# A change to a kernel

A Trainium2 kernel in raw Bass. Each change is traced through the code before it is run; then its result is given, and at the end why.

## The inputs

From the reference program:

~~~python
D_MODEL = 1024
BATCH = 1
SEQ = 256
DEPTH = 2
N_A_LAYERS = DEPTH // 2
N_B_LAYERS = DEPTH - N_A_LAYERS
EPS = 1e-6
PLE_DIM = 256
D_FF = ((8 * D_MODEL // 3 + 255) // 256) * 256
A_KEY_DIM = 128
A_HEADS = D_MODEL // A_KEY_DIM
A_VAL_DIM = D_MODEL // A_HEADS
A_WIDTH = A_HEADS * A_KEY_DIM
A_CHUNK = 64
B_HEADS = 16
B_NOPE = 128
B_ROPE = 64
B_VDIM = 128
B_Q_LORA = 512
B_KV_LORA = 256
Q_BLOCK = 128
ROPE_THETA = 10000.0
CHUNK = 64
NORM_EPS = 1e-6
SB_HEADS = 8
SB_HEAD_DIM = 64
SB_WIDTH = SB_HEADS * SB_HEAD_DIM
POOL_WINDOWS = (2, 4, 8, 16)
POOL_GROUPS = len(POOL_WINDOWS)
POOL_WIDTH = D_MODEL - SB_WIDTH
POOL_GROUP_DIM = POOL_WIDTH // POOL_GROUPS
EVEN_IN_WIDTH = 3 * SB_WIDTH + POOL_WIDTH
EVEN_MIX_WIDTH = SB_WIDTH + POOL_WIDTH
GLA_HEADS = 4
GLA_KEY_WIDTH = D_MODEL // 2
GLA_VALUE_WIDTH = D_MODEL
GLA_KEY_DIM = GLA_KEY_WIDTH // GLA_HEADS
GLA_VALUE_DIM = GLA_VALUE_WIDTH // GLA_HEADS
GLA_GATE_RANK = 16
GLA_TAU = 16.0
FFN_HIDDEN = 2816
CONV_WIDTH = 3
def setup_inputs(seed=0):
    out = dict(first_inputs(seed))
    for name, value in second_inputs(seed + 1).items():
        if name != "x":
            out[name + "_2"] = value
    return out
def setup_inputs(seed=0):
    import zlib
    import numpy as np
    out = dict(_drawn_inputs(seed))
    spreads = {}
    factors = {'a_out_gain': 3.8,
     'kv_norm_in': 8.0,
     'kv_latent_norm': 8.0,
     'b_q_norm': 8.0,
     'mix_norm_even_2': 3.008,
     'sb_q_gain_2': 8.0,
     'sb_k_gain_2': 8.0,
     'mix_norm_odd_2': 3.156,
     'gla_b_a_2': 8.0,
     'gla_o_gain_2': 6.632,
     'ffn_norm_2': 2.941,
     'ffn_conv_b_2': 5.959}
    for name, (base, spread) in spreads.items():
        noise = np.random.default_rng([zlib.crc32(name.encode()), seed]).standard_normal(out[name].shape)
        drawn = base * np.exp(spread * noise) if base else spread * noise
        out[name] = __import__('jax').numpy.asarray(drawn.astype(out[name].dtype))
    for name, factor in factors.items():
        out[name] = (out[name] * factor).astype(out[name].dtype)
    return out
~~~

## The kernel

This version passes the check below. Parts that the changes do not touch are left out, as marked.

~~~python
import numpy as np
from contextlib import ExitStack
import concourse.bass as bass
from concourse import mybir
F32 = mybir.dt.float32
F32R = mybir.dt.float32r
I32 = mybir.dt.int32
ALU = mybir.AluOpType
ACT = mybir.ActivationFunctionType
AX = mybir.AxisListType
P = 128
SEQ = 256
TB = SEQ // P
# ... lines 14 to 18 left out
A_HEADS = 8
# ... lines 20 to 23 left out
GLA_HEADS = 4
# ... lines 25 to 32 left out
LEVELS = 7
# ... lines 34 to 42 left out
def segments(phases):
    segs = {}
    def add(name, n, per, T, tiles):
        segs[name] = Segment(name, n, per, T, tiles)
    behind_latents = {b[1] for a, b in zip(phases, phases[1:]) if a[0] == "kv" and b[0] == "ffn"}
    def ffn(name, w_in, w_out):
# ... lines 49 to 51 left out
            return [(w_out, 2 * j + k, n * P) for k in range(2) for n in range(KD)]
        opening = (4, 8) if name == phases[0][1] or name in behind_latents else (2, 16)
# ... lines 54 to 63 stand in the diff
        t = [("a_w_in", k, c * D + h * P) for k in range(KD) for c in (1, 0)]
        return t + [("a_w_in", k, c * D + h * P) for c in (3, 2) for k in range(KD)]
# ... lines 66 to 79 left out
    for ph in phases:
        kind, name = ph[0], ph[1]
        if kind in ("ffn", "conv"):
# ... lines 83 to 89 stand in the diff
            add(name + ".gate", 1, 4, 16, lambda i, w=ph[2]: [(f"ple_w_gate.{w}", k, (2 * m + n) * P)
                                                              for m in range(4) for k in range(KD) for n in range(2)])
        elif kind == "kv":
            add(name, 1, 2, 12, lambda i: [("kv_w_down", k, c) for k in range(KD) for c in (0, P, (256, 256))])
# ... lines 94 to 138 left out
EXP_LN_SET = "natural_log_exp_and_others"
def build(nc, weights, xT, pT, positions, params, pool_w, w_a2, consts, level_mask, out, phases=PHASES):
    segs, n_units = segments(phases)
# ... lines 142 to 144 left out
    for ph in phases:
        if ph[1] in same_norm:
# ... lines 147 to 155 left out
    with ExitStack() as ctx:
# ... lines 157 to 182 left out
        h_val = sb("h_val", [P, 2, SEQ])
# ... lines 184 to 186 left out
        work = sb("work", [P, 10880])
# ... lines 188 to 198 left out
        mask8 = sb("mask8", [P, 8, P], I32)
# ... lines 200 to 203 left out
        wk = ctx.enter_context(nc.psum_tensor("wk", [P, 4, 512], F32))
# ... lines 205 to 219 left out
        def param(name, col=0, n=1):
            c0 = PARAMS[name][0]
            if type(col) is int:
                return par[:, c0 + col:c0 + col + n]
            return par[:, bass.ds(col + c0, n)]
# ... lines 225 to 234 left out
        def round_unit(act, seg, i, k):
            slot, turn = stream_at(seg, i, k)
            act.wait_ge(S(f"raw_landed{slot}"), turn * 16 + 16)
            need(act, "unit_used", seg.unit(i, k) - SLOTS + 1)
            n = seg.cols(k)
            nc.scalar.activation(w_hi[slot][:, 0:n], raw[slot][:, 0:n], ACT.Copy).then_inc(S("hi_ready"), 1)
        def round_next(act, seg, i, k):
            if type(i) is int:
                u = seg.unit(i, k) + SLOTS
                if u < n_units:
                    round_unit(act, *order[u])
            elif k + SLOTS < seg.per:
# ... lines 247 to 253 stand in the diff
            v.wait_ge(S("hi_ready"), seg.unit(i, k) + 1)
            nc.vector.tensor_tensor(w_lo[slot][:, 0:n], raw[slot][:, 0:n], w_hi[slot][:, 0:n].bitcast(F32),
                                    ALU.subtract).then_inc(S(f"lo_ready{slot}"), 1)
        def unit_done(eng, seg, i, k):
            eng.wait_ge(S("unit_used"), seg.unit(i, k) + 1)
        def use_tiles(pe, seg, i, first, handlers, signal=None, at_tile=None, wide=1):
            n_real = len(seg.tiles(0))
            for n, handler in enumerate(handlers):
                k, at = divmod(first + n * wide, seg.T)
                slot, turn = stream_at(seg, i, k)
                if at == 0:
                    pe.wait_ge(S(f"lo_ready{slot}"), turn + 1)
# ... lines 266 to 280 left out
        def token_tile(dst_of, a_hi, a_lo, start=False):
            def go(hi, lo):
                for b in range(TB):
                    tok = slice(b * P, b * P + P)
# ... lines 285 to 289 left out
        def out_tiles(n_k):
            return [channel_tile(acc[:, n // 2, n % 2 * SEQ:n % 2 * SEQ + SEQ], h_hi[:, k, :], h_lo[:, k, :])
                    for k in range(n_k) for n in range(KD)]
# ... lines 293 to 382 left out
        def act_rstd_behind_final(act, name):
            nf, nn = norm_index["final"], norm_index[name]
            act.wait_ge(S("mean"), nn + 1)
# ... lines 386 to 421 left out
        def act_rstd(act, name):
# ... lines 423 to 428 stand in the diff
            nc.scalar.activation(ln_ms[:, :], bank[:, 0:SEQ], ACT.Ln, bias=eps[:, :]).then_inc(S("ln_mean"), 1)
            nc.scalar.activation(ln_tok[:, :], bank[:, SEQ:SEQ + 2 * TB], ACT.Ln, bias=eps[:, :]).then_inc(S("ln_mean"), 1)
# ... lines 431 to 433 left out
        def dve_rstd(v, name):
            if behind_final(name):
                dve_rstd_behind_final(v, name)
            v.wait_ge(S("rstd_ready"), 2 * norm_index[name] + 2)
        def dve_norm(v, name, update=None):
# ... lines 439 to 451 left out
            for other in same_norm:
                if same_norm[other] == name:
                    for k in range(KD):
# ... lines 455 to 460 stand in the diff
            v.wait_ge(S("squares"), nn + 1)
# ... lines 462 to 466 left out
            nc.vector.tensor_reduce(norm_sum(name)[0], squares.rearrange("p k t -> p t k"), AX.X, ALU.add).then_inc(S("sumsq"), 1)
        def pe_mean(pe, name):
# ... lines 469 to 471 left out
            total, bank = norm_sum(name)
# ... lines 473 to 479 left out
            last.then_inc(S("mean"), 1)
# ... lines 481 to 484 left out
        for ph in phases:
# ... lines 486 to 499 left out
        def pe_ffn(pe, name):
            first, loop, last = ffn_segs(name)
            n0 = ffn_index[name] * NJ
            xs_hi, xs_lo = x_of(name)
            def up(seg, i, j, opening=False):
                for half in range(2):
                    need(pe, "up_read", 2 * (n0 + j) - 1 + half)
                    hs = []
                    for k in range(KD):
                        for n in range(2):
                            bank = wk[:, half + 2 if opening and name in same_norm else half, :]
# ... lines 511 to 550 left out
        def act_ffn(act, name, conv):
# ... lines 552 to 554 left out
            def group(j):
                if conv:
                    for half in range(2):
# ... lines 558 to 560 left out
                        for n in range(2):
                            tile = j * 2 + (22 * half + n)
                            col = (tile + 44 * conv_index[name]) * 4
                            nc.scalar.activation(cv[half][:, n, :], src[:, n, 2:258], ACT.Identity, scale=param("conv", col + 2),
                                                 bias=param("conv", col + 3)).then_inc(S("conv_last"), 1)
# ... lines 566 to 593 left out
            def body(j):
                round_next(act, loop, j, 0)
                round_next(act, loop, j, 1)
                group(j + 1)
                hidden(j + 1, loop.unit(j, 3), j + (ffn_index[name] * (NJ - 1) + 1))
                round_next(act, loop, j, 2)
# ... lines 600 to 602 left out
        def dve_ffn(v, name, conv):
# ... lines 604 to 607 left out
            def group(seg, i, j, ahead=()):
                bank = banks[2:4] if seg is first and name in same_norm else banks[0:2]
# ... lines 610 to 616 left out
                nc.vector.tensor_tensor(ff_gate[:, :, o:o + SEQ], bank[0], over_tokens(rstd[:, :], 2), ALU.mult).then_inc(S("up_read"), 1)
# ... lines 618 to 624 left out
                nc.vector.tensor_tensor(ff_up[:, :, o:o + SEQ], bank[1], over_tokens(rstd[:, :], 2), ALU.mult).then_inc(S("up_read"), 1)
# ... lines 626 to 629 left out
                if conv:
                    for half in range(2):
                        src = (ff_gate, ff_up)[half]
                        for n in range(2):
# ... lines 634 to 637 left out
                            nc.vector.scalar_tensor_tensor(cv[2 + half][:, n, :], src[:, n, 1:257], param("conv", col + 1),
                                                           cv[half][:, n, :], ALU.mult, ALU.add).then_inc(S("conv_one"), 1)
# ... lines 640 to 643 left out
                        for n in range(2):
                            col = (j * 2 + (22 * half + n) + 44 * conv_index[name]) * 4
                            v.wait_ge(S("conv_one"), 4 * (c0 + j) + 2 * half + n + 1)
                            nc.vector.scalar_tensor_tensor(cv[4 + half][:, n, :], src[:, n, 0:256], param("conv", col),
                                                           cv[2 + half][:, n, :], ALU.mult, ALU.add).then_inc(S("conv_two"), 1)
# ... lines 649 to 657 left out
                nc.vector.tensor_tensor(h_val[:, :, :], ff_act, cv[5] if conv else ff_up[:, :, 0:SEQ], ALU.mult).then_inc(S("h_ready"), 1)
                for k in range(2):
                    v.wait_ge(S("h_hi_ready"), 2 * (n0 + j) + (k + 1))
                    nc.vector.tensor_tensor(h_lo[:, k, :], h_val[:, k, :], h_hi[:, k, :].bitcast(F32), ALU.subtract).then_inc(S("h_lo_ready"), 1)
# ... lines 662 to 677 left out
        class Steps:
            def __init__(self, sem, *names):
                self.sem, self.names = sem, names
            def done(self, ins, name):
                assert name in self.names
                ins.then_inc(S(self.sem), 1)
            def after(self, eng, i, name):
                need(eng, self.sem, i * len(self.names) + (self.names.index(name) + 1))
        def scan(out_, decay, add, first=0.0):
            return nc.vector.tensor_tensor_scan(out_, decay, add, first, ALU.mult, ALU.add)
        def mul(out_, a, b):
            return nc.vector.tensor_tensor(out_, a, b, ALU.mult)
# ... lines 690 to 696 left out
        def tiles(ap, n):
# ... lines 698 to 715 stand in the diff
                x_lo_ready(pe, name, k)
                use_tiles(pe, seg[0], seg[1], each * k, handlers[each * k:each * k + each])
        def side_by_side(*hs):
            return [h for group in zip(*hs) for h in group]
        def x_tiles(dst, start, tokens=False):
            if tokens:
                return [token_tile(dst, x_hi[:, k, :], x_lo[:, k, :], start and k == 0) for k in range(KD)]
            return [channel_tile(dst, x_hi[:, k, :], x_lo[:, k, :], start and k == 0) for k in range(KD)]
        hg_f, hg_r, hg_q, hg_k, hg_lf, hg_b, hg_ex, hg_qt, hg_kt, hg_st, hg_v, hg_g, hg_sg, hg_sq, hg_ln, hg_rms, hg_n = take(
            256, 512, 256, 256, 256, 256, 2048, 2048, 2048, 384, 256, 256, 256, 256, 256, 256, 256)
# ... lines 726 to 731 stand in the diff
        HG_A_OUT_GATE = Steps("hgrn_gate_sigmoid", "sigmoid")
        HG_A_SQUARE = Steps("hgrn_square", "square")
        HG_A_OUT = Steps("hgrn_act_out", "ln", "rms", "hi")
# ... lines 735 to 741 stand in the diff
        def halves(ap, m):
            view = ap.rearrange("p (n h m) -> p n h m", h=2, m=m)
            return view[:, :, 0, :], view[:, :, 1, :]
# ... lines 745 to 817 stand in the diff
            proj0, proj1, loop, out0, out1 = mixer_segs("hgrn")
            def rms(i):
                HG_P_MEAN.after(act, i, "mean")
                HG_A_OUT.done(nc.scalar.activation(hg_ln, wk[:, 3, 0:SEQ], ACT.Ln, bias=eps[:, :]), "ln")
                HG_A_OUT.after(act, i, "ln")
                HG_A_OUT.done(nc.scalar.activation(hg_rms, hg_ln, ACT.Exp, scale=-0.5), "rms")
            def sigmoids(i):
                HG_V_PREP.after(act, i, "f")
                HG_A_GATES.done(nc.scalar.activation(hg_r[:, 0:SEQ], hg_f, ACT.Sigmoid), "f")
# ... lines 827 to 833 stand in the diff
                HG_A_GATES.after(act, i, "f")
                HG_A_GATES.done(nc.scalar.activation(hg_lf, hg_r[:, 0:SEQ], ACT.Ln, scale=one_lb[:, h], bias=lb[:, h]), "log_f")
            def decays(i):
                HG_V_PREP.after(act, i, "diff")
                HG_A_GATES.done(nc.scalar.activation(hg_ex, hg_diff, ACT.Exp), "decays")
            def square(i):
                HG_P_O.after(act, i, "o")
                HG_A_SQUARE.done(nc.scalar.activation(hg_sq, wk[:, 2, 0:SEQ], ACT.Square), "square")
            def hi(i):
# ... lines 843 to 852 stand in the diff
                decays(i + 1)
# ... lines 854 to 859 stand in the diff
            HG_A_0.done(nc.scalar.activation(small[:, 16:24], small[:, 32:40], ACT.Exp), "e0")
            HG_A_0.done(nc.scalar.activation(small[:, 24:32], small[:, 40:48], ACT.Exp), "e1")
# ... lines 862 to 867 stand in the diff
            decays(0)
# ... lines 869 to 874 stand in the diff
            square(0)
            round_next(act, proj1, 0, 2)
# ... lines 877 to 892 stand in the diff
                if type(i) is int and i == 0:
                    v.wait_ge(S("mean"), norm_index["hgrn"] + 1)
                else:
                    v.wait_ge(S("hgrn_f_q_done"), i)
# ... lines 897 to 908 stand in the diff
                    lower, upper = halves(hg_b, m)
                    last = lower[:, :, m - 1:m].to_broadcast([P, P // m, m])
                    c = slice(level * P, level * P + P)
# ... lines 912 to 916 left out
            def scaled(i):
                HG_A_GATES.after(v, i, "decays")
                for level in range(LEVELS + 1):
# ... lines 920 to 925 left out
                    last = mul(kt_low, k_low, hg_ex[:, c].rearrange("p (n m) -> p n m", m=m))
                HG_V_PREP.done(last, "scaled")
            def value_gate(i):
                for b in range(TB):
                    last = nc.vector.tensor_scalar(hg_v[:, b * P:b * P + P], wk[:, 1, SEQ + b * P:SEQ + b * P + P],
# ... lines 931 to 981 stand in the diff
            HG_V_0.done(nc.vector.reciprocal(small[:, 56:64], small[:, 48:56]), "recip")
            HG_V_0.after(v, 0, "recip")
            HG_V_0.done(mul(lb, small[:, 16:24], small[:, 56:64]), "lb")
# ... lines 985 to 1008 stand in the diff
            top = small[:, 48:56]
# ... lines 1010 to 1019 left out
        def pe_ple(pe, name):
            inp, gate, p0 = segs[name + ".in"], segs[name + ".gate"], ple_index[name]
# ... lines 1022 to 1039 left out
        def act_ple(act, name):
            inp, gate, p0 = segs[name + ".in"], segs[name + ".gate"], ple_index[name]
# ... lines 1042 to 1059 left out
        def dve_ple(v, name):
            gate, p0 = segs[name + ".gate"], ple_index[name]
# ... lines 1062 to 1067 left out
                PL_V.done(nc.vector.tensor_tensor(tiles(pl_gate, 2), tiles(acc[:, i, :], 2), over_tokens(rstd[:, :], 2), ALU.mult), "scaled")
# ... lines 1069 to 1078 left out
        _, la_sq, la_ln, la_rms, la_n, kr_in, kr_a, kr_b = take(1600, 1024, 256, 256, 1024, 256, 256, 256)
        def latent_of(name):
            return (2, "mean256", "kv_latent_norm", c_hi, c_lo) if name == "kv" else (4, "mean512", "b_q_norm", q_hi, q_lo)
        def pe_latent(pe, name):
            seg, li = segs[name], latent_index[name]
            nk, mean = latent_of(name)[:2]
# ... lines 1085 to 1095 left out
        def pe_latent_mean(pe, name):
# ... lines 1097 to 1103 left out
            if name == "kv":
                pe.wait_ge(S("kr_scaled"), 1)
                nc.tensor.matmul(wk[:, 1, SEQ:512], const("rotate"), kr_in, start=True, stop=True, skip_group_check=True).then_inc(S("kr_rotated"), 1)
# ... lines 1107 to 1142 left out
            LA_V.done(nc.vector.tensor_tensor(lat[:, 0:2, :], tiles(wk[:, 0, :], 2), over_tokens(rstd[:, :], 2), ALU.mult), "first")
# ... lines 1144 to 1189 left out
        ml_qn, ml_qr0, ml_qa, ml_qb, _, ml_kn, ml_vt, ml_v, ml_s, ml_e, ml_p, ml_pt, ml_stat, ml_qr = take(
            512, 256, 256, 256, 256, 512, 512, 512, 768, 768, 768, 768, 16, 512)
# ... lines 1192 to 1297 left out
            def hi(i):
                ML_V_OUT.after(act, i, "o")
                need(act, "unit_used", out_used("mla", i))
                ML_A_OUT.done(nc.scalar.activation(h_hi[:, :, :], h_val[:, :, :], ACT.Copy), "hi")
            def body(i):
                hi(i - 1)
                exp(i)
                for k in range(loop.per):
                    round_next(act, loop, i - 1, k)
# ... lines 1307 to 1361 left out
            def out(i):
                ML_P_O.after(v, i, "o")
                ML_V_OUT.done(nc.vector.tensor_copy(h_val[:, :, :], tiles(wk[:, 0, :], 2)), "o")
            def lo(i):
                ML_V_OUT.after(v, i, "o")
                ML_A_OUT.after(v, i, "hi")
                ML_V_OUT.done(nc.vector.tensor_tensor(h_lo[:, :, :], h_val[:, :, :], h_hi[:, :, :].bitcast(F32), ALU.subtract), "lo")
# ... lines 1369 to 1422 left out
            def mean(i):
                EV_A_SQUARE.after(pe, i, "square")
                EV_P_MEAN.done(nc.tensor.matmul(wk[:, 0, :], const("mean64"), ev_sq, start=True, stop=True, skip_group_check=True), "mean")
# ... lines 1426 to 1498 left out
            def square(i):
                EV_V_QK.after(act, i, "qk")
                EV_P_MEAN.after(act, i - 1, "mean")
                EV_A_SQUARE.done(nc.scalar.activation(ev_sq, ev_qk, ACT.Square), "square")
            def rms(i):
                EV_P_MEAN.after(act, i, "mean")
                EV_A_RMS.done(nc.scalar.activation(ev_ln, wk[:, 0, :], ACT.Ln, bias=eps[:, :]), "ln")
                EV_A_RMS.after(act, i, "ln")
                EV_V_NORMED.after(act, i - 1, "k")
                EV_A_RMS.done(nc.scalar.activation(ev_rms, ev_ln, ACT.Exp, scale=-0.5), "rms")
# ... lines 1509 to 1520 left out
            def hi(i):
                EV_V_OUT.after(act, i, "pool")
                need(act, "unit_used", out_used("even", i))
                EV_A_OUT.done(nc.scalar.activation(h_hi[:, :, :], h_val[:, :, :], ACT.Copy), "hi")
# ... lines 1525 to 1554 left out
            def normed(i):
                EV_A_RMS.after(v, i, "rms")
                EV_P_Z.after(v, i - 1, "z")
                EV_V_NORMED.done(nc.vector.scalar_tensor_tensor(ev_q, ev_qk[:, 0:SEQ], sb_gain, ev_rms[:, 0:SEQ], ALU.mult, ALU.mult), "q")
                EV_V_NORMED.done(nc.vector.scalar_tensor_tensor(ev_k, ev_qk[:, SEQ:512], param("sb_k_gain_2"), ev_rms[:, SEQ:512],
                                                                ALU.mult, ALU.mult), "k")
# ... lines 1561 to 1594 left out
            def lo(i):
                EV_A_OUT.after(v, i, "hi")
                EV_V_OUT.done(nc.vector.tensor_tensor(h_lo[:, :, :], h_val[:, :, :], h_hi[:, :, :].bitcast(F32), ALU.subtract), "lo")
# ... lines 1598 to 1735 left out
            def square(i):
                OD_P_O.after(act, i, "o")
                OD_P_LOGIT.after(act, i, "mean")
                OD_A_SQUARE.done(nc.scalar.activation(od_sq, wk[:, 3, :], ACT.Square), "square")
            def rms(i):
                OD_P_LOGIT.after(act, i + 1, "logit" if i + 1 < GLA_HEADS else "mean")
                OD_A_OUT.done(nc.scalar.activation(od_ln, wk[:, 0, 0:SEQ], ACT.Ln, bias=eps[:, :]), "ln")
                OD_A_OUT.after(act, i, "ln")
                OD_V_OUT.after(act, i - 1, "normed")
                OD_A_OUT.done(nc.scalar.activation(od_rms, od_ln, ACT.Exp, scale=-0.5), "rms")
            def hi(i):
                OD_V_OUT.after(act, i, "y")
                need(act, "unit_used", out_used("odd", i))
                OD_A_OUT.done(nc.scalar.activation(h_hi[:, :, :], h_val[:, :, :], ACT.Copy), "hi")
# ... lines 1750 to 1782 left out
        def dve_odd(v):
# ... lines 1784 to 1832 left out
            def normed(i):
                OD_A_OUT.after(v, i, "rms")
                OD_V_OUT.after(v, i - 1, "y")
                OD_V_OUT.done(nc.vector.tensor_tensor(tiles(od_n, 2), tiles(wk[:, 3, :], 2), over_tokens(od_rms, 2), ALU.mult), "normed")
# ... lines 1837 to 1845 left out
            def lo(i):
                OD_A_OUT.after(v, i, "hi")
                OD_V_OUT.done(nc.vector.tensor_tensor(h_lo[:, :, :], h_val[:, :, :], h_hi[:, :, :].bitcast(F32), ALU.subtract), "lo")
# ... lines 1849 to 1854 left out
            for i in range(GLA_HEADS):
                has_next = i + 1 < GLA_HEADS
# ... lines 1857 to 1875 left out
        def _(sp):
            tables_behind = segs[angles_in + ".loop"] if angles_in else next(iter(segs.values()))
            for s in segs.values():
# ... lines 1879 to 1882 left out
                def load(i, k, row, turn):
                    slot = stream_at(s, i, k)[0]
                    need(sp, f"lo_ready{slot}", turn)
                    n = s.cols(k)
                    sp.dma_start(raw[slot][:, 0:n], w[row][:, 0:n]).then_inc(S(f"raw_landed{slot}"), 16)
                straight = s.n if s.n == 1 else int(s.base < SLOTS)
                for i in range(straight):
                    for k in range(s.per):
                        load(i, k, i * s.per + k, stream_at(s, i, k)[1])
                        if s.unit(i, k) == 0:
                            sp.dma_start(par[:, :], params).then_inc(S("params_landed"), 16)
                            sp.dma_start(x[:, :, :], xT).then_inc(S("x_landed"), 16)
                            sp.dma_start(pos_i[:, :], positions.to_broadcast([P, SEQ])).then_inc(S("pos_landed"), 16)
# ... lines 1896 to 1903 left out
                if s is tables_behind:
                    sp.dma_start(cst[:, N_EARLY:], consts[:, N_EARLY:]).then_inc(S("tables_landed"), 16)
                    sp.dma_start(mask8[:, :, :], level_mask).then_inc(S("mask_landed"), 16)
# ... lines 1907 to 1913 left out
        def _(g):
            nc.gpsimd.memset(zero[:, :].bitcast(F32), 0.0).then_inc(S("zero_ready"), 1)
            nc.gpsimd.memset(eps[:, :], EPS).then_inc(S("eps_ready"), 1)
            for s in segs.values():
                if s.name in rests_on_dve:
                    continue
                def rest(i, k):
                    slot = stream_at(s, i, k)[0]
                    g.wait_ge(S("hi_ready"), s.unit(i, k) + 1)
                    n = s.cols(k)
                    for a in range(0, n, REST_COLS):
                        b = min(a + REST_COLS, n)
                        last = nc.gpsimd.tensor_tensor(w_lo[slot][:, a:b], raw[slot][:, a:b],
                                                       w_hi[slot][:, a:b].bitcast(F32), ALU.subtract)
# ... lines 1928 to 1934 stand in the diff
                            rest(i, k)
        @block.scalar
        def _(act):
            round_unit(act, *order[0])
            if angles_in is None:
# ... lines 1940 to 1953 left out
        def _(pe):
# ... lines 1955 to 1969 left out
        def _(v):
# ... lines 1971 to 1998 left out
def declare_and_build(nc, shapes, phases=PHASES):
# ... lines 2000 to 2032 left out
    before = (j < s) * 1.0
# ... lines 2034 to 2062 left out
def _inputs(a, phases=PHASES):
# ... lines 2064 to 2071 left out
    conv = np.concatenate([a["ffn_conv_w_2"], a["ffn_conv_b_2"][:, None, :]], axis=1)
    conv = conv.reshape(2, 4, 44, P).transpose(3, 0, 2, 1).reshape(P, 2 * 44 * 4)
# ... lines 2074 to 2092 left out
~~~

## The check

Each version is built for the chip and then run in the instruction-level simulator with its race detector on. The run must end, and the outputs must be finite and agree with the reference within bounds. A version can fail by a data race, a semaphore race, a deadlock, NaN or inf, wrong values, a read of memory that it has not written, or a refusal by the build. The simulator fills memory that was never written with NaN and refuses most reads of bytes that still belong to an earlier tile.

## Change 1, to the kernel above

~~~diff
--- before.py
+++ after.py
@@ -54,10 +54,12 @@
         add(name + ".first", 1, *opening, lambda i: up(0))
         add(name + ".loop", NJ - 1, 3, 16, lambda i: up(i + 1) + down(i))
         add(name + ".last", 1, 1, 16, lambda i: down(NJ - 1))
-    def mixer(name, n, proj, out, first, loop, last, opening=None):
+    def mixer(name, n, proj, out, first, loop, last, opening=None, closing=None):
         add(name + ".proj0", 1, *first, lambda i: (opening or proj)(0))
         add(name + ".proj1", 1, *first, lambda i: proj(1))
-        add(name + ".loop", n - 2, *loop, lambda i: proj(i + 2) + out(i))
+        add(name + ".loop", n - 2 - bool(closing), *loop, lambda i: proj(i + 2) + out(i))
+        if closing:
+            add(name + ".close", 1, *loop, lambda i: closing(proj(n - 1), out(n - 3)))
         add(name + ".out0", 1, *last, lambda i: out(n - 2))
         add(name + ".out1", 1, *last, lambda i: out(n - 1))
     def hgrn_proj(h):
@@ -83,7 +85,7 @@
             ffn(name, *ph[2:4])
         elif kind == "hgrn":
             mixer(name, A_HEADS, hgrn_proj, lambda h: [("a_w_out", h, n * P) for n in range(KD)],
-                  (3, 11), (3, 14), (1, 8))
+                  (3, 11), (3, 14), (1, 8), closing=lambda p, o: p[:28] + o + p[28:])
         elif kind == "ple":
             add(name + ".in", 1, 1, 16, lambda i, w=ph[2]: [(f"ple_w_in.{w}", k, (2 * m + n) * P)
                                                             for m in range(4) for k in range(2) for n in range(2)])
@@ -247,7 +249,8 @@
                 round_unit(act, seg, i, k + SLOTS)
             else:
                 round_unit(act, seg, i + 1, k + SLOTS - seg.per)
-        rests_on_dve = [ph[1] + ".loop" for ph in phases if ph[0] in ("ffn", "conv")]
+        rests_on_dve = [ph[1] + ".loop" for ph in phases if ph[0] in ("ffn", "conv", "hgrn")] + ["hgrn.close"]
+        rests_on_dve_too = [("hgrn.proj1", 2)]
         def dve_rest(v, seg, i, k):
             slot = stream_at(seg, i, k)[0]
             n = seg.cols(k)
@@ -423,6 +426,8 @@
             if behind_final(name):
                 return act_rstd_behind_final(act, name)
             nn = norm_index[name]
+            if name == "hgrn":
+                nc.scalar.preload_act_table_set(EXP_LN_SET)
             act.wait_ge(S("mean"), nn + 1)
             act.wait_ge(S("eps_ready"), 1)
             bank = norm_bank(name)
@@ -455,6 +460,8 @@
                         dve_x(v, other, k)
             if behind_final(name):
                 dve_sumsq(v, "final")
+            if name == "hgrn":
+                nc.vector.memset(hg_qt, 0.0)
             dve_sumsq(v, name)
         def dve_sumsq(v, name):
             nn = norm_index[name]
@@ -698,18 +705,22 @@
             return ap.rearrange("p (n t) -> p n t", n=n)
         def mixer_segs(name):
             return [segs[f"{name}.{s}"] for s in ("proj0", "proj1", "loop", "out0", "out1")]
+        def mixer_heads(name):
+            return mixer_segs(name)[2].n + (3 if name + ".close" in segs else 2)
         def out_used(name, i):
             _, _, loop, out0, _ = mixer_segs(name)
             if type(i) is int:
                 if i == 0:
                     return 0
-                if i == loop.n + 1:
+                if i == mixer_heads(name) - 1:
                     return out0.unit(0, 1)
             return loop.unit(i - 1, loop.per)
         def proj_place(name, i):
             proj0, proj1, loop, _, _ = mixer_segs(name)
             if type(i) is int and i < 2:
                 return (proj0, proj1)[i], 0
+            if name + ".close" in segs and type(i) is int and i == loop.n + 2:
+                return segs[name + ".close"], 0
             return loop, i - 2
         def opening_tiles(pe, name, seg, handlers, each):
             for k in range(KD):
@@ -726,6 +737,7 @@
         hg_diff = tmp[:, :, :].rearrange("p k t -> p (k t)")
         HG_ROUNDS = ((LEVELS, 0, 1, 2), (3, 4, 5, 6))
         HG_P_SCORES = Steps("hgrn_scores", "round_a", "across", "round_b")
+        HG_P_LAST = Steps("hgrn_scores", "across", "round_a", "round_b")
         HG_P_O = Steps("hgrn_o", "o")
         HG_P_MEAN = Steps("hgrn_o_mean", "mean")
         HG_A_GATES = Steps("hgrn_sigmoids", "f", "minus_f", "log_f", "decays")
@@ -735,7 +747,8 @@
         HG_V_PREP = Steps("hgrn_prepared", "f", "q", "k", "b", "diff", "scaled")
         HG_V_VALUES = Steps("hgrn_values", "v", "gate")
         HG_V_GATHER = Steps("hgrn_gathered", "a0", "a1", "a2", "a3", "across", "b0", "b1", "b2", "b3")
-        HG_V_OUT = Steps("hgrn_out", "normed", "y", "lo")
+        HG_V_LAST = Steps("hgrn_gathered", "across", "a0", "a1", "a2", "a3", "b0", "b1", "b2", "b3")
+        HG_V_OUT = Steps("hgrn_out", "gated", "y", "lo")
         HG_V_0 = Steps("hgrn_setup", "max", "m0", "m1", "sum", "recip", "lb", "one_minus", "zeroed")
         HG_A_0 = Steps("hgrn_act_setup", "e0", "e1")
         lb, one_lb = small[:, 0:8], small[:, 8:16]
@@ -745,73 +758,102 @@
         def pe_hgrn(pe):
             proj0, _, loop, out0, out1 = mixer_segs("hgrn")
             kt, qt = tiles(hg_kt, 8), tiles(hg_qt, 8)
-            def round_(i, rnd):
+            def level_scores(level, bank, n):
+                for blk in range(TB):
+                    tok = slice(blk * P, blk * P + P)
+                    keys, queries = (kt[:, level, tok], qt[:, level, tok]) if level < LEVELS else (hg_k[:, tok], hg_q[:, tok])
+                    c = (2 * n + blk) * P
+                    last = nc.tensor.matmul(wk[:, bank, c:c + P], keys, queries, start=(n == 0 and blk == 0), stop=True,
+                                            skip_group_check=True)
+                return last
+            def round_(i, rnd, scores=HG_P_SCORES):
                 for slot, level in enumerate(HG_ROUNDS[rnd]):
-                    b, n = divmod(slot, 2)
-                    for blk in range(TB):
-                        tok = slice(blk * P, blk * P + P)
-                        keys, queries = (kt[:, level, tok], qt[:, level, tok]) if level < LEVELS else (hg_k[:, tok], hg_q[:, tok])
-                        c = (2 * n + blk) * P
-                        last = nc.tensor.matmul(wk[:, 2 + b, c:c + P], keys, queries, start=(n == 0 and blk == 0), stop=True,
-                                                skip_group_check=True)
-                HG_P_SCORES.done(last, ("round_a", "round_b")[rnd])
+                    last = level_scores(level, 2 + slot // 2, slot % 2)
+                scores.done(last, ("round_a", "round_b")[rnd])
+            def across(i, scores=HG_P_SCORES):
+                scores.done(nc.tensor.matmul(wk[:, 0, 0:P], kt[:, LEVELS, 0:P], qt[:, LEVELS, P:SEQ], start=True, stop=True,
+                                        skip_group_check=True), "across")
             def mean(i):
                 HG_A_SQUARE.after(pe, i, "square")
                 HG_P_MEAN.done(nc.tensor.matmul(wk[:, 3, 0:SEQ], const("mean128"), hg_sq, start=True, stop=True,
                                                 skip_group_check=True), "mean")
-            f_q = side_by_side(x_tiles(wk[:, 0, 0:SEQ], True), x_tiles(wk[:, 0, SEQ:512], False))
-            def body(i, has_next=True, has_last=True):
-                seg = proj_place("hgrn", i + 1)
-                if has_next:
-                    if has_last:
-                        HG_V_GATHER.after(pe, i - 1, "across")
-                    else:
-                        HG_V_PREP.after(pe, i, "q")
-                    use_tiles(pe, *seg, 0, f_q[:8])
-                if has_last:
-                    mean(i - 1)
-                if has_next:
-                    use_tiles(pe, *seg, 8, f_q[8:], "hgrn_f_q_done", 15)
-                if has_next and not has_last:
-                    HG_V_VALUES.after(pe, i, "gate")
-                    use_tiles(pe, *seg, 16, x_tiles(wk[:, 1, 0:SEQ], True) + token_x)
-                HG_V_PREP.after(pe, i, "scaled")
-                if has_last:
-                    HG_V_OUT.after(pe, i - 1, "normed")
-                round_(i, 0)
-                if has_next and has_last:
-                    HG_V_VALUES.after(pe, i, "gate")
-                    use_tiles(pe, *seg, 16, x_tiles(wk[:, 1, 0:SEQ], True) + token_x)
-                if has_next:
-                    HG_V_PREP.after(pe, i + 1, "q")
-                else:
-                    HG_V_GATHER.after(pe, i - 1, "across")
-                HG_P_SCORES.done(nc.tensor.matmul(wk[:, 0, 0:P], kt[:, LEVELS, 0:P], qt[:, LEVELS, P:SEQ], start=True, stop=True,
-                                                  skip_group_check=True), "across")
-                if not has_next:
-                    HG_V_OUT.after(pe, i - 1, "lo")
-                    use_tiles(pe, out0, 0, 0, out_tiles(1))
-                HG_V_GATHER.after(pe, i, "a3")
-                round_(i, 1)
-                if has_last and has_next:
-                    HG_V_OUT.after(pe, i - 1, "lo")
-                    use_tiles(pe, *seg, 32, out_tiles(1))
+            def o(i):
                 HG_V_GATHER.after(pe, i, "b3")
                 HG_V_VALUES.after(pe, i, "v")
                 nc.tensor.matmul(wk[:, 2, 0:SEQ], hg_v[:, 0:P], hg_st[:, 0:SEQ], start=True, stop=False, skip_group_check=True)
                 HG_P_O.done(nc.tensor.matmul(wk[:, 2, P:SEQ], hg_v[:, P:SEQ], hg_st[:, SEQ:384], start=False, stop=True,
                                              skip_group_check=True), "o")
+            f_q = side_by_side(x_tiles(wk[:, 0, 0:SEQ], True), x_tiles(wk[:, 0, SEQ:512], False))
+            gate_x = x_tiles(wk[:, 1, 0:SEQ], True)
             token_x = x_tiles(lambda b: wk[:, 1, SEQ + b * P:SEQ + b * P + P], False, tokens=True)
+            def first_body():
+                seg = proj_place("hgrn", 1)
+                HG_V_PREP.after(pe, 0, "q")
+                use_tiles(pe, *seg, 0, f_q, "hgrn_f_q_done", 15)
+                HG_V_VALUES.after(pe, 0, "gate")
+                use_tiles(pe, *seg, 16, gate_x)
+                HG_V_PREP.after(pe, 0, "scaled")
+                round_(0, 0)
+                use_tiles(pe, *seg, 24, token_x[:4])
+                HG_V_PREP.after(pe, 1, "q")
+                across(0)
+                HG_V_GATHER.after(pe, 0, "a3")
+                round_(0, 1)
+                use_tiles(pe, *seg, 28, token_x[4:])
+                o(0)
+            def body(i, closing=False):
+                seg = proj_place("hgrn", i + 1)
+                HG_V_GATHER.after(pe, i - 1, "across")
+                use_tiles(pe, *seg, 0, f_q[:8])
+                mean(i - 1)
+                use_tiles(pe, *seg, 8, f_q[8:], "hgrn_f_q_done", 15)
+                HG_V_PREP.after(pe, i, "scaled")
+                HG_V_OUT.after(pe, i - 1, "gated")
+                HG_A_OUT.after(pe, i - 1, "ln")
+                round_(i, 0)
+                HG_V_VALUES.after(pe, i, "gate")
+                use_tiles(pe, *seg, 16, gate_x + (token_x[:4] if closing else token_x))
+                HG_V_PREP.after(pe, i + 1, "q")
+                across(i)
+                HG_V_GATHER.after(pe, i, "a3")
+                round_(i, 1)
+                HG_V_OUT.after(pe, i - 1, "lo")
+                use_tiles(pe, *seg, 28 if closing else 32, out_tiles(1))
+                o(i)
+            def last_body():
+                i = A_HEADS - 1
+                seg = proj_place("hgrn", i)
+                use_tiles(pe, *seg, 36, token_x[4:6])
+                mean(i - 1)
+                use_tiles(pe, *seg, 38, token_x[6:])
+                HG_V_PREP.after(pe, i, "scaled")
+                HG_V_GATHER.after(pe, i - 1, "across")
+                across(i, HG_P_LAST)
+                HG_V_OUT.after(pe, i - 1, "gated")
+                HG_A_OUT.after(pe, i - 1, "ln")
+                round_(i, 0, HG_P_LAST)
+                HG_V_VALUES.after(pe, i, "gate")
+                for n, level in enumerate(HG_ROUNDS[1][:2]):
+                    level_scores(level, 1, n)
+                HG_V_LAST.after(pe, i, "across")
+                for n, level in enumerate(HG_ROUNDS[1][2:]):
+                    last = level_scores(level, 0, n)
+                HG_P_LAST.done(last, "round_b")
+                o(i)
+                HG_V_OUT.after(pe, i - 1, "lo")
+                use_tiles(pe, out0, 0, 0, out_tiles(1)[:2])
+                mean(i)
+                use_tiles(pe, out0, 0, 2, out_tiles(1)[2:])
             opening_tiles(pe, "hgrn", (proj0, 0), f_q, 2)
-            use_tiles(pe, proj0, 0, 16, x_tiles(wk[:, 1, 0:SEQ], True))
+            use_tiles(pe, proj0, 0, 16, gate_x)
             pe_mean(pe, "hgrn")
             pe_clear_acc(pe, "hgrn")
             use_tiles(pe, proj0, 0, 24, token_x)
-            body(0, has_last=False)
+            first_body()
             with pe.Fori(0, loop.n) as r:
                 body(r + 1)
-            body(A_HEADS - 1, has_next=False)
-            mean(A_HEADS - 1)
+            body(loop.n + 1, closing=True)
+            last_body()
             HG_V_OUT.after(pe, A_HEADS - 1, "lo")
             last_outputs(pe, out1, 1)
         def act_hgrn(act):
@@ -827,7 +869,7 @@
                 HG_A_GATES.done(nc.scalar.activation(hg_r[:, SEQ:512], hg_f, ACT.Sigmoid, scale=-1.0), "minus_f")
             def out_sigmoid(i):
                 HG_V_VALUES.after(act, i, "gate")
-                HG_V_OUT.after(act, i - 1, "y")
+                HG_V_OUT.after(act, i - 1, "gated")
                 HG_A_OUT_GATE.done(nc.scalar.activation(hg_sg, hg_g, ACT.Sigmoid), "sigmoid")
             def log_f(i):
                 h = bass.ds(i, 1)
@@ -843,10 +885,13 @@
                 HG_V_OUT.after(act, i, "y")
                 need(act, "unit_used", out_used("hgrn", i))
                 HG_A_OUT.done(nc.scalar.activation(h_hi[:, 0, :], h_val[:, 0, :], ACT.Copy), "hi")
+            def exp_ln_tables():
+                nc.scalar.preload_act_table_set(EXP_LN_SET)
             def body(i):
                 rms(i - 1)
                 sigmoids(i + 1)
                 out_sigmoid(i)
+                exp_ln_tables()
                 log_f(i + 1)
                 hi(i - 1)
                 round_next(act, loop, i - 1, 0)
@@ -854,6 +899,27 @@
                 round_next(act, loop, i - 1, 1)
                 square(i)
                 round_next(act, loop, i - 1, 2)
+            def last_bodies():
+                i = A_HEADS - 2
+                close = segs["hgrn.close"]
+                rms(i - 1)
+                round_next(act, close, 0, 0)
+                sigmoids(i + 1)
+                out_sigmoid(i)
+                exp_ln_tables()
+                log_f(i + 1)
+                hi(i - 1)
+                decays(i + 1)
+                square(i)
+                rms(i)
+                hi(i)
+                round_next(act, close, 0, 1)
+                out_sigmoid(i + 1)
+                exp_ln_tables()
+                round_next(act, close, 0, 2)
+                square(i + 1)
+                rms(i + 1)
+                hi(i + 1)
             act_norm(act, "hgrn")
             round_next(act, proj0, 0, 0)
             HG_V_0.after(act, 0, "m1")
@@ -862,6 +928,7 @@
             round_next(act, proj0, 0, 1)
             act_rstd(act, "hgrn")
             sigmoids(0)
+            exp_ln_tables()
             HG_V_0.after(act, 0, "one_minus")
             log_f(0)
             round_next(act, proj0, 0, 2)
@@ -869,6 +936,7 @@
             round_next(act, proj1, 0, 0)
             sigmoids(1)
             out_sigmoid(0)
+            exp_ln_tables()
             log_f(1)
             round_next(act, proj1, 0, 1)
             decays(1)
@@ -877,16 +945,11 @@
             with act.Fori(0, loop.n - 1) as r:
                 body(r + 1)
             body(loop.n)
-            rms(A_HEADS - 2)
-            out_sigmoid(A_HEADS - 1)
-            hi(A_HEADS - 2)
-            square(A_HEADS - 1)
+            last_bodies()
             round_next(act, out0, 0, 0)
-            rms(A_HEADS - 1)
-            hi(A_HEADS - 1)
         def dve_hgrn(v):
-            proj0, _, loop, _, out1 = mixer_segs("hgrn")
-            dve_rstd(v, "hgrn")
+            proj0, proj1, loop, _, out1 = mixer_segs("hgrn")
+            close = segs["hgrn.close"]
             blocks = hg_st.rearrange("p (b t) -> p b t", b=3)[:, 0:3:2, :]
             diff_q, diff_k = hg_diff[:, 0:1024], hg_diff[:, 1024:2048]
             def f(i):
@@ -897,12 +960,13 @@
                 HG_V_PREP.done(mul(hg_f, wk[:, 0, 0:SEQ], rstd[:, :]), "f")
             def q(i):
                 HG_V_PREP.done(nc.vector.scalar_tensor_tensor(hg_q, wk[:, 0, SEQ:512], A_SCALE, rstd[:, :], ALU.mult, ALU.mult), "q")
-            def prepare(i):
+            def sums(i):
                 HG_A_GATES.after(v, i, "minus_f")
                 h = bass.ds(i, 1)
                 HG_V_PREP.done(nc.vector.tensor_scalar(hg_k, hg_r[:, SEQ:512], one_lb[:, h], None, ALU.mult), "k")
                 HG_A_GATES.after(v, i, "log_f")
                 HG_V_PREP.done(scan(hg_b, const("restart"), hg_lf), "b")
+            def differences(i):
                 HG_V_PREP.after(v, i, "b")
                 for level in range(LEVELS):
                     m = 64 >> level
@@ -931,51 +995,93 @@
                                                    rstd_tok[:, 2 * b:2 * b + 1], None, ALU.mult)
                 HG_V_VALUES.done(last, "v")
                 HG_V_VALUES.done(mul(hg_g, wk[:, 1, 0:SEQ], rstd[:, :]), "gate")
-            def gather(i, rnd):
-                HG_P_SCORES.after(v, i, ("round_a", "round_b")[rnd])
+            def gather(i, rnd, scores=HG_P_SCORES, steps=HG_V_GATHER, banks=(2, 3)):
+                scores.after(v, i, ("round_a", "round_b")[rnd])
                 for n, level in enumerate(HG_ROUNDS[rnd]):
                     if n:
-                        HG_V_GATHER.after(v, i, "ab"[rnd] + str(n - 1))
+                        steps.after(v, i, "ab"[rnd] + str(n - 1))
                     elif rnd:
-                        HG_V_GATHER.after(v, i, "a3")
+                        steps.after(v, i, "a3")
                     nc.vector.tensor_copy(small[:, 63:64], small[:, 62:63])
-                    data = wk[:, 2 + n // 2, n % 2 * SEQ:n % 2 * SEQ + SEQ].rearrange("p (b t) -> p b t", b=2)
-                    HG_V_GATHER.done(nc.vector.copy_predicated(blocks, mask8[:, level, :].unsqueeze(1).to_broadcast([P, 2, P]), data),
-                                     "ab"[rnd] + str(n))
-            def normed(i):
+                    data = wk[:, banks[n // 2], n % 2 * SEQ:n % 2 * SEQ + SEQ].rearrange("p (b t) -> p b t", b=2)
+                    steps.done(nc.vector.copy_predicated(blocks, mask8[:, level, :].unsqueeze(1).to_broadcast([P, 2, P]), data),
+                               "ab"[rnd] + str(n))
+            def across(i, scores=HG_P_SCORES, steps=HG_V_GATHER):
+                scores.after(v, i, "across")
+                steps.done(nc.vector.tensor_copy(hg_st[:, P:SEQ], wk[:, 0, 0:P]), "across")
+            def gated(i):
+                HG_A_SQUARE.after(v, i, "square")
+                HG_A_OUT_GATE.after(v, i, "sigmoid")
+                HG_V_OUT.done(nc.vector.scalar_tensor_tensor(hg_n, wk[:, 2, 0:SEQ], param("a_out_gain"), hg_sg, ALU.mult, ALU.mult), "gated")
+            def y(i):
+                HG_V_OUT.after(v, i, "gated")
                 HG_A_OUT.after(v, i, "rms")
-                HG_V_OUT.done(mul(hg_n, wk[:, 2, 0:SEQ], hg_rms), "normed")
-            def y(i):
-                HG_V_OUT.after(v, i, "normed")
-                HG_A_OUT_GATE.after(v, i, "sigmoid")
-                HG_V_OUT.done(nc.vector.scalar_tensor_tensor(h_val[:, 0, :], hg_n, param("a_out_gain"), hg_sg, ALU.mult, ALU.mult), "y")
+                HG_V_OUT.done(mul(h_val[:, 0, :], hg_n, hg_rms), "y")
             def lo(i):
                 HG_A_OUT.after(v, i, "hi")
                 HG_V_OUT.done(nc.vector.tensor_tensor(h_lo[:, 0, :], h_val[:, 0, :], h_hi[:, 0, :].bitcast(F32), ALU.subtract), "lo")
-            def body(i, has_next=True, has_last=True):
-                if has_last:
-                    normed(i - 1)
-                if has_next:
-                    f(i + 1)
-                if has_last:
-                    y(i - 1)
-                    HG_P_O.after(v, i - 1, "o")
-                if not has_next:
-                    lo(i - 1)
+            def rest(i, k):
+                dve_rest(v, *((close, 0) if type(i) is int and i == loop.n else (loop, i)), k)
+            def next_values(i):
+                HG_P_O.after(v, i, "o")
+                HG_A_OUT_GATE.after(v, i, "sigmoid")
+                value_gate(i + 1)
+            def first_body():
+                f(1)
+                rest(0, 0)
+                gather(0, 0)
+                q(1)
+                sums(1)
+                across(0)
+                gather(0, 1)
+                differences(1)
+                rest(0, 1)
+                scaled(1)
+                next_values(0)
+            def body(i):
+                gated(i - 1)
+                f(i + 1)
+                y(i - 1)
+                HG_P_O.after(v, i - 1, "o")
                 gather(i, 0)
-                if has_next:
-                    q(i + 1)
-                    prepare(i + 1)
-                    if has_last:
-                        lo(i - 1)
-                HG_P_SCORES.after(v, i, "across")
-                HG_V_GATHER.done(nc.vector.tensor_copy(hg_st[:, P:SEQ], wk[:, 0, 0:P]), "across")
+                rest(i - 1, 2)
+                q(i + 1)
+                sums(i + 1)
+                differences(i + 1)
+                lo(i - 1)
+                rest(i, 0)
+                across(i)
                 gather(i, 1)
-                if has_next:
-                    scaled(i + 1)
-                    HG_P_O.after(v, i, "o")
-                    HG_A_OUT_GATE.after(v, i, "sigmoid")
-                    value_gate(i + 1)
+                rest(i, 1)
+                scaled(i + 1)
+                next_values(i)
+            def last_bodies():
+                i = A_HEADS - 2
+                gated(i - 1)
+                f(i + 1)
+                y(i - 1)
+                rest(i - 1, 2)
+                HG_P_O.after(v, i - 1, "o")
+                gather(i, 0)
+                q(i + 1)
+                sums(i + 1)
+                differences(i + 1)
+                lo(i - 1)
+                across(i)
+                gather(i, 1)
+                scaled(i + 1)
+                gated(i)
+                y(i)
+                unit_done(v, close, 0, 2)
+                next_values(i)
+                HG_P_O.after(v, i, "o")
+                across(i + 1, HG_P_LAST, HG_V_LAST)
+                gather(i + 1, 0, HG_P_LAST, HG_V_LAST)
+                gather(i + 1, 1, HG_P_LAST, HG_V_LAST, (1, 0))
+                lo(i)
+                gated(i + 1)
+                y(i + 1)
+                lo(i + 1)
             HG_A_0.after(v, 0, "e1")
             HG_V_0.done(nc.vector.tensor_tensor(small[:, 48:56], small[:, 16:24], small[:, 24:32], ALU.add), "sum")
             HG_V_0.after(v, 0, "sum")
@@ -985,24 +1091,24 @@
             HG_V_0.after(v, 0, "lb")
             HG_V_0.done(nc.vector.tensor_scalar(one_lb, lb, -1.0, 1.0, ALU.mult, ALU.add), "one_minus")
             nc.vector.memset(small[:, 62:63], 0.0)
-            nc.vector.memset(hg_qt, 0.0)
             nc.vector.memset(hg_kt, 0.0)
             HG_V_0.done(nc.vector.memset(hg_st, 0.0), "zeroed")
             HG_V_0.after(v, 0, "zeroed")
             v.wait_ge(S("mask_landed"), 16)
+            dve_rstd(v, "hgrn")
             f(0)
             q(0)
             unit_done(v, proj0, 0, 2)
             value_gate(0)
-            prepare(0)
+            sums(0)
+            differences(0)
+            dve_rest(v, proj1, 0, 2)
             scaled(0)
-            body(0, has_last=False)
-            with v.Fori(0, loop.n) as r:
+            first_body()
+            with v.Fori(0, loop.n - 1) as r:
                 body(r + 1)
-            body(A_HEADS - 1, has_next=False)
-            normed(A_HEADS - 1)
-            y(A_HEADS - 1)
-            lo(A_HEADS - 1)
+            body(loop.n)
+            last_bodies()
             return dve_add_acc(v, "hgrn", 1.0, out1)
         def dve_hgrn_bounds(v):
             l0, l1 = param("a_lb_logits", 0, 8), param("a_lb_logits", 8, 8)
@@ -1928,7 +2034,8 @@
                     last.then_inc(S(f"lo_ready{slot}"), 1)
                 if s.n == 1:
                     for k in range(s.per):
-                        rest(0, k)
+                        if (s.name, k) not in rests_on_dve_too:
+                            rest(0, k)
                 else:
                     with g.Fori(0, s.n) as i:
                         for k in range(s.per):
~~~

### Trace

1. Hunks in order.
- `mixer` gains `closing`: for hgrn the loop has 5 trips and a `hgrn.close` segment of 3 units.
- Tile order in close is `p[:28] + o + p[28:]`.
- `rests_on_dve` takes `hgrn.loop` and `hgrn.close`, and `rests_on_dve_too` takes proj1 unit 2, touching `w_lo` and `lo_ready{slot}`.
- `act_rstd` preloads a table. `dve_norm` memsets `hg_qt`.
- `mixer_heads`, `out_used`, `proj_place` are re-indexed.
- `HG_P_LAST` and `HG_V_LAST` reorder steps; `normed` becomes `gated`.
- PE, ACT and DVE bodies are rewritten (wk banks 0 to 3, `hg_st`, `hg_n`, `hg_sg`, `hg_rms`, `h_val`).
- DVE setup moves before `dve_rstd`. gpsimd skips ("hgrn.proj1", 2).

2. Tile indices. A projection has 32 tiles: f/q 0-15, gate 16-23, values 24-31. In close, values 0-3 are 24-27, out(5) is 28-35, values 4-7 are 36-39. PE `body(6, closing=True)` uses 16..27, then 28..35; `last_body` uses 36,37 and 38,39. With T=14 the units start at 0, 14, 28, so unit 2 ends at tile 39. The output is proj(7) with out(5), as in `closing(proj(n - 1), out(n - 3))`. Loop trips 0..4 carry proj 2..6 and out 0..4, matching PE i=1..5. This closes.

3. `out_used`: i=5 gives loop base+15, i=6 gives base+18 (end of close, contiguous), i=7 gives `out0.unit(0, 1)`. `mixer_heads` is 5+3=8. Other mixers give loop.n+2, so `- 1` is the old value. Closed.

4. Are all low parts made exactly once? DVE: `dve_rest(v, proj1, 0, 2)`; first body loop 0 units 0,1; body(i) makes (i-1,2), (i,0), (i,1) for i=1..4 in `v.Fori(0, loop.n - 1)`; `body(5)` makes (4,2) and close 0,1 by `i == loop.n`; `last_bodies` makes `rest(5, 2)`, close 2. gpsimd skips precisely these. Each `dve_rest` waits `hi_ready`, which follows `unit_used`, so increments of one `lo_ready` by two engines are separated by PE's use. Closed.

5. ACT rounding: assuming the SLOTS of three that the per-3 loops indicate (its line is left out), proj0 rounds proj1, proj1 rounds loop 0, body(i) rounds loop i, body(5) rounds close, and `round_next(act, close, 0, k)` rounds out0, out1 and the following unit. The sequence is unbroken.

6. Opening, can it cycle? DVE `dve_rest(proj1, 2)` needs ACT `round_next(proj0, 0, 2)`, which needs proj0 unit 2 used and `log_f(0)`; DVE has issued `one_minus` and f(0) already. PE tile 22 in gate_x needs proj1.2, available before `scaled(0)`. `rest(0, 0)` needs `round_next(proj1, 0, 0)`, which ACT does before `sigmoids(1)` and which needs only tiles 0-10. `gather(0, 0)` needs PE round_a, which needs `scaled(0)` and gate_x. `rest(0, 1)` needs proj1.1 used, tile 21, before round_a. No cycle.

7. Middle trip, i=5. DVE `gather(5, 0)` precedes `rest(4, 2)`; PE reaches round_a with only tiles 0-15, in units 0 and 1, made already. Tile 28 then waits for unit 2, which DVE makes next; ACT rounded it in body(4) after `square(4)`, needing o(4), already past. `rest(5, 0)` needs `round_next(loop, 4, 0)`, after `hi(4)`, which needs y(4), done earlier. `lo(4)` comes before PE's `HG_V_OUT.after(pe, 4, "lo")`. `rest(5, 1)` follows loop 4.1 used at tile 27, before across. Closed.

8. End, DVE against PE and ACT. `f(7)` needs tile 15 of close, with close 0,1 made. ACT `round_next(close, 0, 0)` needs tile 13. `gather(6, 0)` needs gated(5), ln(5), scaled(6). `across(6)` needs tiles to 27 and q(7). `o(6)` needs lo(5), which DVE issues before across. `gated(6)` needs square(6). `y(6)` needs rms(6), from mean(6), which PE issues after tiles 36,37; unit 2 is ready. `hi(6)` needs tile 39, issued behind mean(6) with no further wait on DVE. `unit_done(v, close, 0, 2)` then allows value_gate(7). No cycle.

9. Does `value_gate(7)` read incomplete bank 1? o(6) no longer follows tiles 36-39, so `HG_P_O.after(v, 6, "o")` would not suffice. The line `unit_done(v, close, 0, 2)` supplies the order.

10. Last scores. Semaphore counts: P_LAST across=22, round_a=23, round_b=24; V_LAST across=64, a3=68, b3=72, and `o(7)` waits the old b3, also 72. PE writes across to bank 0 after GATHER across(6) and scaled(7), which follows q(7)'s read. Round_a into banks 2,3 waits gated(6) and ln(6). Levels 3,4 enter bank 1 after VALUES gate(7); levels 5,6 enter bank 0 after V_LAST across. DVE reads `(1, 0)` in that order after round_b, and between across(7) and round_b DVE reads banks 2,3 only. The first matmul in each bank has start. The Trainium skill's PSUM page says start clears bits over the whole bank, and the old values are consumed. o(7) into bank 2 waits b3; mean(7) into bank 3 is later. Closed.

11. PSUM sharing in gating: `gated` reads bank 2 and first waits `HG_A_SQUARE`, so ACT's read is complete. PE's next write waits gated. Bank 3 is read only by ln, and PE now waits "ln". No collision.

12. Reused SBUF. Does `rms(i)` overwrite `hg_rms` before y(i-1)? ACT passes hi(i-1), which waits y(i-1): body order, then hi(5) before rms(6), hi(6) before rms(7). `hg_sg` is guarded by gated(i-1), its only reader. `hg_sq`: rms waited the previous mean before each square. `h_val`: lo(5) precedes y(6), lo(6) precedes y(7), and lo waits hi. `h_lo` follows hi and its unit wait. `hg_st`: `HG_P_O.after(v, 6, "o")` precedes across(7). kt/qt: scaled(7) follows gather(6,1). `hg_diff`: scaled waited decays before the next differences. Step order of A_OUT and V_OUT stays ln, rms, hi and gated, y, lo. Closed.

13. The moved memsets. `hg_qt` covers work columns 3840-5887 and is cleared before `dve_sumsq`; `hg_kt` and `hg_st` before the rstd wait. Does norm scratch (`squares`, `ln_ms`) live there? Those allocation lines are left out; `hg_diff` is a `tmp` view of the same p-k-t layout, but nothing printed settles it. Earlier FFN readers of work feed `h_val` and the accumulated x, so they precede. The DVE queue is in order, and `zeroed` still covers the qt clear.

14. Does `dve_rstd` placed later block anyone? ACT `act_rstd` waits for mean and eps, and PE's first wait in `first_body` is q(0). e0/e1 are issued before act_rstd. f and q still follow rstd. The preloads name the set for Ln and Exp before those activations. Operands gain no new engine or memory: `gated` has one PSUM input, as normed had.

15. Weighing. No cycle, missing wait or index mismatch appears. The riskiest new access is value_gate(7) on bank 1 and its reuse for scores, closed by `unit_done(v, close, 0, 2)` and `HG_V_VALUES.after(pe, i, "gate")`. What remains is the unseen placement of norm scratch beside the early memsets. The forecast is a pass.

Verdict before the run: it passes the check (chance of passing: 82 in 100).

### Result

The version passed the check.

## Why change 1 passed

A near version failed with a data race:

~~~text
RaceCondition: Single-core race (core 0)
READ(work) without proper synchronization with prior op WRITE(work) which is DVE instruction #179, but this READ is only synchronized with DVE instructions through #176.
Prior Instruction I-8760 : DVE TensorScalarPtr wait:S[hgrn_prepared]>=6 out=[dt.float32@work_set+768:[[10880, 128], [1, 256]]] in=[dt.float32@wk_set+256:[[2048, 128], [1, 256]], 0.08838834764831845, dt.float32@rstd_set:[[256, 128], [1, 256]]] op0=AluOpType.mult reverse0=False op1=AluOpType.mult reverse1=False apply_transpose=False is_tensor_scalar_addr=False is_scalar_tensor_tensor=True is_tensor_tensor_scan=False negate_second_output=False  update:S[hgrn_prepared]++1
[cut]
~~~

From that version to this one:

~~~diff
--- before.py
+++ after.py
@@ -1030,7 +1030,6 @@
                 f(1)
                 rest(0, 0)
-                HG_V_PREP.after(v, 0, "scaled")
+                gather(0, 0)
                 q(1)
-                gather(0, 0)
                 sums(1)
                 across(0)
~~~

The rule is in the code. `q(1)` overwrites `hg_q`, and PE's round A of head 0 still reads it: for level 7, `level_scores` takes `hg_k[:, tok], hg_q[:, tok]`. PE's wait on "scaled" (`hgrn_prepared` at 6) orders that read after `q(0)` only. The overwrite needs an order in the other direction. In `first_body` it comes from `gather(0, 0)` standing before `q(1)`: the gather starts with `scores.after(v, i, ...)`, so `hgrn_scores` must reach 1, which PE signals on the last matmul of the round. The same wait also precedes `sums(1)`, which rewrites `hg_k`.

The near version waits there only for `HG_V_PREP.after(v, 0, "scaled")`, DVE's own step, and gathers after `q(1)`. The message fits. The write carries `hgrn_prepared>=6`, multiplies `wk_set+256` by 0.088 and `rstd`, and lands at `work_set+768`; 256 + 512 = 768 is `hg_q`. `scaled(0)`, `f(1)`, `rest(0, 0)`, `q(1)` fit #176 to #179. The reader is not named; likely it is PE's level 7 matmul. `body` and `last_bodies` keep the same order, gather before `q(i + 1)`. A run of this version on a chip is not run.

The trace in hindsight. The forecast was right. No single step decided the real risk: steps 6 to 8 place `gather(0, 0)`, `gather(5, 0)` and `gather(6, 0)` correctly but only in search of cycles, and step 12 lists reused SBUF without `hg_q`, the buffer the near version races on, or `hg_k`, which the same matmul reads and which the near version still gathers before rewriting. Step 11 is false: "Bank 3 is read only by ln"; `gather` has `banks=(2, 3)` and reads it too, held by the a3 and b3 waits. Steps 5 and 13 rested on left-out lines (SLOTS; norm scratch and FFN use of `work`). The pass settles step 13's doubt for the simulator.

To carry over. When a DVE sequence that prepares the next head is moved against a gather, check for each single-buffered operand that the wait before its overwrite counts the PE matmuls that read it, not the DVE's own earlier step.
